# A change to a kernel

A Trainium2 kernel in raw Bass. Each change is traced through the code before it is run; then its result is given, and at the end why.

## The inputs

From the reference program:

~~~python
D_MODEL = 1024
BATCH = 1
SEQ = 256
DEPTH = 1
N_MEM = 256
D_MIX = D_MODEL
HEAD_DIM = 64
NSA_HEADS = 8
NSA_KV_HEADS = 2
NSA_WIDTH = NSA_HEADS * HEAD_DIM
NSA_KV_WIDTH = NSA_KV_HEADS * HEAD_DIM
CONV_WIDTH = D_MIX - NSA_WIDTH
CONV_K = 3
CMP_LEN = 32
CMP_STRIDE = 16
CMP_HIDDEN = 256
SEL_LEN = 64
N_SEL = 16
WINDOW = 512
Q_BLK = 128
ROPE_THETA = 10000.0
XATTN_HEADS = 4
XATTN_HEAD_DIM = D_MODEL // XATTN_HEADS
N_EXPERTS = 32
TOP_K = 4
D_FF = D_MODEL
SWIGLU_LIMIT = 7.0
SWIGLU_ALPHA = 1.702
MOE_BLK = 128
RMS_EPS = 1e-5
NEG_INF = -1e30
FORCED = 1e30
IN_SIZES = (NSA_WIDTH, NSA_KV_WIDTH, NSA_KV_WIDTH, NSA_KV_WIDTH, NSA_KV_WIDTH, NSA_KV_WIDTH, NSA_KV_WIDTH, 3 * NSA_HEADS, CONV_WIDTH, CONV_WIDTH, CONV_WIDTH)
IN_COLS = NSA_WIDTH + 6 * NSA_KV_WIDTH + 3 * NSA_HEADS + 3 * CONV_WIDTH
kernel_name = 'hymba_nsa_shortconv_moe_block'
~~~

The reference program's inputs, by name, type and shape:

~~~text
x: float32 [1, 256, 1024]
mem: float32 [1, 256, 1024]
positions: int32 [1, 256]
g_mix_norm: float32 [1, 1024]
w_mix_in: float32 [1, 1024, 2840]
cmp_pos_k: float32 [1, 32, 64]
cmp_pos_v: float32 [1, 32, 64]
cmp_w1_k: float32 [1, 2048, 256]
cmp_b1_k: float32 [1, 256]
cmp_w2_k: float32 [1, 256, 64]
cmp_w1_v: float32 [1, 2048, 256]
cmp_b1_v: float32 [1, 256]
cmp_w2_v: float32 [1, 256, 64]
conv_w: float32 [1, 3, 512]
g_nsa_out: float32 [1, 512]
g_conv_out: float32 [1, 512]
w_mix_out: float32 [1, 1024, 1024]
g_xattn_norm: float32 [1, 1024]
g_mem_norm: float32 [1, 1024]
w_xq: float32 [1, 1024, 1024]
w_xkv: float32 [1, 1024, 2048]
w_xo: float32 [1, 1024, 1024]
g_moe_norm: float32 [1, 1024]
w_router: float32 [1, 1024, 32]
b_router: float32 [1, 32]
w_gate_up: float32 [1, 32, 1024, 2048]
b_gate_up: float32 [1, 32, 2048]
w_down: float32 [1, 32, 1024, 1024]
b_down: float32 [1, 32, 1024]
g_final: float32 [1024]
~~~

## The kernel

This version passes the check below. Parts that the changes do not touch are left out, as marked.

~~~python
import numpy as np
import concourse.bass as bass
from concourse import mybir
from contextlib import ExitStack
F32 = mybir.dt.float32
F32R = mybir.dt.float32r
BF16 = mybir.dt.bfloat16
I32 = mybir.dt.int32
ALU = mybir.AluOpType
ACT = mybir.ActivationFunctionType
AX = mybir.AxisListType.X
P = 128
BANK = 512
D = 1024
S = 256
T = S // P
KC = D // P
# ... lines 18 to 26 left out
E = 32
FF = 1024
# ... lines 29 to 39 left out
R_MIX, R_XA, R_MEM, R_MOE, R_NSA, R_CNV, R_B1, R_CW, R_POS, R_END, R_XG = 0, 8, 16, 24, 32, 36, 40, 44, 56, 88, 88
def links(eng, default):
    count = {}
    def link(ins, sem=None):
        sem = default if sem is None else sem
# ... lines 45 to 49 left out
def trunk(nc, x, mem, positions, g_mix_norm, w_mix_in, cmp_pos_k, cmp_pos_v, cmp_w1_k, cmp_b1_k,
# ... lines 51 to 54 left out
    with ctx:
        def sb(name, shape, dt=F32):
            return ctx.enter_context(nc.sbuf_tensor(name, shape, dt))
        def sem(name):
            return ctx.enter_context(nc.semaphore(name))
        with ExitStack() as early:
            def parts(name, shape):
                return early.enter_context(nc.sbuf_tensor(name, shape, F32R))
            R_p = parts("R_p", [P, 24576])
            XM_p, MK_p = parts("XM_p", [P, 4096]), parts("MK_p", [P, 2048])
            convT_p = parts("convT_p", [P, 1024])
            A_p, H_p, XMT_p = parts("A_p", [P, 8192]), parts("H_p", [P, T * D]), parts("XMT_p", [P, 4096])
            QK_p = parts("QK_p", [P, 4096])
        R = sb("R", [P, 24576])
        XM = sb("XM", [P, 4096])
        MK = sb("MK", [P, KC, S])
        convT = sb("convT", [P, CC, S])
        A = sb("A", [P, 8192])
        H = sb("H", [P, T, D])
        XMT = sb("XMT", [P, 4096])
        QK = sb("QK", [P, 4096])
        for part, whole in ((QK_p, QK), (R_p, R), (XM_p, XM), (MK_p, MK), (convT_p, convT), (A_p, A), (H_p, H), (XMT_p, XMT)):
# ... lines 77 to 81 left out
        MV = mem_raw
        xtf, mtf = XMT[:, 0:2048], XMT[:, 2048:4096]
        XT = xtf.rearrange("p (k n) -> p k n", k=KC)
        ROW_AT = [(R, R_p, kc * ROWC) for kc in range(6)] + [(R, R_p, 22528), (A, A_p, ROWB * ROWC)]
# ... lines 86 to 89 left out
        w_o2 = R[:, 16384:24576].rearrange("p (h k n) -> p h k n", h=2, k=KC)
        tail = R[:, 16384:24576]
        w_a = A[:, :].rearrange("p (k n) -> p k n", k=KC)
# ... lines 93 to 95 left out
        prm = sb("prm", [P, R_END + KC])
# ... lines 97 to 107 left out
        QA, KA = QK[:, 0:2048], QK[:, 2048:4096]
# ... lines 109 to 130 left out
        xsf = XM[:, 0:2048]
        mkf = MK[:, :, :].rearrange("p a b -> p (a b)")
        x_hi = XS_p[:, :].rearrange("p (k n) -> p k n", k=KC)
        x_lo = XMT_p[:, 0:2048].rearrange("p (k n) -> p k n", k=KC)
        m_hi = XMT_p[:, 2048:4096].rearrange("p (k n) -> p k n", k=KC)
# ... lines 136 to 141 stand in the diff
        def raw(u):
            base, at = unit_raw(u)
            return base[:, at:at + BANK]
        def low(u):
# ... lines 146 to 157 stand in the diff
        u_sb = QA[:, 1024:2048].rearrange("p (t n) -> p t n", t=T)
        b_sb = xsf[:, 0:1024].rearrange("p (t n) -> p t n", t=T)
        conv_y = convT[:]
        sq = QA[:, 0:1024].rearrange("p (t c n) -> p t c n", t=T, c=4)
        early = R[:, 10240:12288]
# ... lines 163 to 186 left out
        U_FIRST = 2
        U_AT = {0: 6, 1: 3, 2: 5, 3: 4, 4: 4, 5: 4, 6: 4}
        U_AHEAD = 5
# ... lines 190 to 199 stand in the diff
        gcl, ucl, sgm, hmf, orow = (A[:, 5632 + 512 * i:6144 + 512 * i] for i in range(5))
        hTm = hmf.rearrange("p (c n) -> p c n", c=4)
        junk = [A[:, 5632:6656], A[:, 6656:7680]]
# ... lines 203 to 238 left out
        def bank(i, n=1):
            return ps[:, i * BANK:(i + n) * BANK]
# ... lines 241 to 243 left out
        pe_unit, act_uhi, dve_ulo = sem("pe_unit"), sem("act_uhi"), sem("dve_ulo")
# ... lines 245 to 249 left out
        ld_c1, ld_out, ld_xv, ld_xk, ld_q2, ld_o2 = (sem("ld_c1"), sem("ld_out"), sem("ld_xv"),
                                                            sem("ld_xk"), sem("ld_q2"), sem("ld_o2"))
        ld_bias, ld_end, ld_gain = sem("ld_bias"), sem("ld_end"), sem("ld_gain")
# ... lines 253 to 255 left out
        act_part, pool_res = sem("act_part"), sem("pool_res")
# ... lines 257 to 261 left out
        act_rows = sem("act_rows")
        dve_rem, act_trig = sem("dve_rem"), sem("act_trig")
# ... lines 264 to 272 stand in the diff
                                                         sem("dve_cp"), sem("pe_cpt"))
# ... lines 274 to 276 left out
        dve_sm = sem("dve_sm")
# ... lines 278 to 283 stand in the diff
        pe_lg, dve_ng, act_gx, dve_g, pe_cnt, dve_flg = (sem("pe_lg"), sem("dve_ng"), sem("act_gx"), sem("dve_g"),
# ... lines 285 to 304 left out
        CNV_GROUP = [(0, 2), (0, 2), (1, 3), (1, 3), (1, 3), (2, 3), (2, 3), (2, 3)]
# ... lines 306 to 311 stand in the diff
            return (FILLS * k + j) % RING
# ... lines 313 to 316 left out
        with nc.Block() as block:
            @block.sync
            def _(sp):
                sp.dma_start(gm_rows[:], g_mix_norm[0].rearrange("(k n) -> k n", n=P)).then_inc(ld_gain, 16)
                for t in range(T):
                    sp.dma_start(H[:, t, :], x_v[:, t, :]).then_inc(ld_x[t], 16)
                for kc in range(KC):
                    base, _, at = ROW_AT[kc]
                    sp.dma_start(base[:, at:at + ROWC], w_mix_in[0, kc * P:(kc + 1) * P, 0:ROWC]).then_inc(ld_row[ROW_GROUP[kc][0]], 16)
# ... lines 326 to 342 left out
                for kc in range(KC):
                    sp.dma_start(w_cnv[:, kc, :], w_mix_in[0, kc * P:(kc + 1) * P, ROWC:ROWC + 3 * CONVW]
                                 ).then_inc(ld_cnv[CNV_GROUP[kc][0]], 16)
                sp.wait_ge(pe_rk, KC)
                sp.dma_start(w_xv, chunked(w_xkv[0, :, D:2 * D])).then_inc(ld_xv, 16)
                for v, w in enumerate((cmp_w1_k, cmp_w1_v)):
                    sp.dma_start(w_c1[:, v, :, :], w[0].rearrange("(m p) n -> p m n", p=P)).then_inc(ld_c1, 16)
                sp.wait_ge(pe_hid, 1)
                sp.dma_start(w_a, chunked(w_xkv[0, :, 0:D])).then_inc(ld_xk, 16)
                sp.wait_ge(pe_unit, UNITS_V)
# ... lines 353 to 356 left out
                sp.dma_start(w_out[:, J:J + CC, :], chunked(w_mix_out[0, NSA:D, :])).then_inc(ld_out, 16)
                sp.wait_ge(pe_kT, 4)
                sp.dma_start(w_a, chunked(w_xq[0])).then_inc(ld_q2, 16)
                sp.wait_ge(pe_ss, 2)
# ... lines 361 to 370 stand in the diff
                    else:
                        f = (j - GU_FILLS) * 4 * P
                        src = w_down[0, e, f:f + 4 * P, :].rearrange("o (p c) n -> p (o c n)", c=4)
                    return sp.dma_start(ring[slot], src)
# ... lines 375 to 386 stand in the diff
                            sp.wait_ge(freed, n - RING + 1)
                        fill(slice(k, k + 1), j, ring_slot(k, j)).then_inc(arrived[ring_slot(k, j)], 16)
                sp.wait_ge(freed, FILLS * (E - 1))
                sp.dma_start(gfin, g_final.rearrange("(a n) -> a n", a=1).to_broadcast([P, D])).then_inc(ld_end, 16)
# ... lines 391 to 400 left out
                for t in range(T):
                    sp.wait_ge(f_out, t + 1)
                    sp.dma_start(out_v[:, t, :], H[:, t, :]).then_inc(st_out, 16)
                sp.wait_ge(st_out, 16 * T)
            @block.gpsimd
            def _(pool):
# ... lines 407 to 421 left out
                def weight_low(i):
                    c = MIX_ORDER[i]
                    pool.wait_ge(act_whi, i + 1)
                    nc.gpsimd.tensor_tensor(wo_lo[:, c, :], w_out[:, c, :], wo_hi[:, c, :], ALU.subtract).then_inc(pool_wlo, 1)
# ... lines 426 to 447 left out
                for n in (2, 1):
                    pool.wait_ge(act_part, 3 - n)
                    link(nc.gpsimd.tensor_tensor(b_raw[0:n * E], b_raw[0:n * E], b_prt[0:n * E], ALU.subtract), pool_res)
            @block.scalar
            def _(act):
                link = links(act, act_seq)
                def root(t, src, junk):
                    link(nc.scalar.activation(junk, src, ACT.Square, accum_out=ss[:, t:t + 1]))
                    return nc.scalar.activation(rst[:, t:t + 1], ss[:, t:t + 1], ACT.Sqrt, bias=eps[:], scale=1.0 / D)
# ... lines 457 to 460 left out
                def x_high(b):
# ... lines 462 to 464 left out
                    for a in range(2):
                        c = 2 * b + a
                        nc.scalar.activation(x_hi[:, c, :], bank(3 + 4 * (b % 2))[:, a * S:(a + 1) * S], ACT.Copy,
                                             scale=gmx[:, c:c + 1]).then_inc(act_xhi, 1)
                def row_high(kc):
                    act.wait_ge(ld_row[ROW_GROUP[kc][0]], 16 * ROW_GROUP[kc][1])
                    if kc >= ROWB:
                        act.wait_ge(pe_rk, kc - ROWB + 1)
                    base, _, at = ROW_AT[kc]
                    for n, w in ((0, BANK), (1, BANK), (2, ROWC - 2 * BANK)):
                        nc.scalar.copy(row_hi[kc % ROWB][:, n * BANK:n * BANK + w], base[:, at + n * BANK:at + n * BANK + w]
                                       ).then_inc(act_rhi, 1)
                def unit_high(u):
                    q, kc = u // KC, u % KC
                    if q < 3:
# ... lines 480 to 490 stand in the diff
                row_high(1)
# ... lines 492 to 495 left out
                for t in range(T):
                    act.wait_ge(ld_x[t], 16)
                    root(t, H[:, t, :], early_junk).then_inc(act_sqrt, 1)
                    row_high(4 + t)
                act.wait_ge(ld_mem, 32)
                for t in range(T):
                    root(2 + t, mem_raw[:, t, :], early_junk).then_inc(act_sqrt, 1)
# ... lines 503 to 512 left out
                def rows_out(t):
                    pr = bank(4 * t, 3)
                    nc.scalar.copy(kraw[:, t], pr[:, NSA:NSA + 768].rearrange("p (k n) -> p k n", k=3)[:, :, 0:P]).then_inc(act_rows, 1)
                    nc.scalar.activation(vrow[:, t, :, :], pr[:, 640:1408].rearrange("p (k n) -> p k n", k=3)[:, :, 0:P],
                                         ACT.Copy, scale=rst[:, t:t + 1]).then_inc(act_rows, 1)
# ... lines 518 to 530 left out
                act.wait_ge(pe_unit, 2 * KC)
                for t in range(T):
                    nc.scalar.activation(u_sb[:, t, :], bank(UNIT_BANKS[1][t]), ACT.Copy, scale=rst[:, t:t + 1]).then_inc(act_cb, 1)
                    unit_high(19 + t)
                def mem_high(b):
                    act.wait_ge(pe_xmT, 4 + b + 1)
                    for a in range(2):
                        c = 2 * b + a
                        nc.scalar.activation(m_hi[:, c, :], bank((0, 4, 2, 6)[b])[:, a * S:(a + 1) * S], ACT.Copy,
                                             scale=prm[:, R_MEM + c:R_MEM + c + 1]).then_inc(act_xhi, 1)
                def taps_first(i):
# ... lines 542 to 545 left out
                    nc.scalar.activation(conv_y[:, i, :], uT, ACT.Copy, scale=prm[:, R_CW + 8 + i:R_CW + 8 + i + 1]).then_inc(act_cy, 1)
# ... lines 547 to 553 left out
                unit_high(23)
# ... lines 555 to 557 left out
                for u in range(24, 28):
                    unit_high(u)
# ... lines 560 to 566 stand in the diff
                for u in range(28, UNITS_X + U_FIRST + U_AHEAD):
                    unit_high(u)
# ... lines 569 to 571 left out
                for c in range(CC):
                    nc.scalar.activation(mix_hi[1][:, c, :], conv_y[:, c, :], ACT.Copy,
                                         scale=prm[:, R_CNV + c:R_CNV + c + 1]).then_inc(act_thi, 1)
                def kv_out(i):
                    q, t = i // T, i % T
                    act.wait_ge(pe_unit, (q + 4) * KC)
                    dst = MV if q < 2 else k_rows
                    nc.scalar.activation(dst[:, t, (q % 2) * BANK:(q % 2 + 1) * BANK], bank(UNIT_BANKS[3 + q][t]), ACT.Copy,
                                         scale=rst[:, 2 + t:3 + t]).then_inc(act_kv, 1)
# ... lines 581 to 598 left out
                def hidden_out():
                    act.wait_ge(pe_hid, 1)
                    nc.scalar.copy(hid, bank(3)[:, 0:CHID]).then_inc(act_hid, 1)
                def hidden_exp():
                    act.wait_ge(dve_hx, 1)
                    nc.scalar.activation(hy, hy, ACT.Exp, scale=-2.0 * 0.7978845608028654).then_inc(act_hs, 1)
# ... lines 605 to 618 left out
                def o_high(t):
                    act.wait_ge(pe_pv, t + 1)
                    o = bank(7 if t == 0 else 3).rearrange("p (j n) -> p j n", j=J)
                    for j in range(J):
                        nc.scalar.activation(mix_hi[0][:, j, t * P:(t + 1) * P], o[:, j, :], ACT.Copy,
                                             scale=prm[:, R_NSA + j:R_NSA + j + 1]).then_inc(act_thi, 1)
# ... lines 625 to 654 left out
                        weight_high(i)
                        i += 1
# ... lines 657 to 669 stand in the diff
                        ins = nc.scalar.activation(XT[:, c, t * P:(t + 1) * P], bank(4 * t + 1)[:, (c - 4) * P:(c - 3) * P],
                                                   ACT.Copy, scale=prm[:, row + c:row + c + 1])
# ... lines 672 to 684 stand in the diff
                    act.wait_ge(dve_m2, t + 1)
                    act.wait_ge(pe_two, TWO["qT", t])
                    for h in range(XH):
                        nc.scalar.activation(P2[:, t, h, :], bank(4 * t + 2, 2)[:, h * S:(h + 1) * S], ACT.Exp,
                                             bias=cnm[:, XH * t + h:XH * t + h + 1], scale=XD ** -0.5,
                                             accum_out=csm[:, XH * t + h:XH * t + h + 1]).then_inc(act_e2, 1)
                second("qT", 1, 5, qo_second(1))
                def pv_second(t):
                    act.wait_ge(pe_two, TWO["pv", t])
                    act.wait_ge(dve_sum2, t + 1)
                    for h in (2, 3):
# ... lines 696 to 711 stand in the diff
                for t in range(T):
                    act.wait_ge(dve_h2, 2 * t + 2)
                    act.wait_ge(pe_two, TWO["oT", t])
                    root(t, H[:, t, :], early_junk).then_inc(act_rt, 1)
                    second_gain("h2T", t, R_MOE)
# ... lines 717 to 720 left out
                nc.scalar.copy(hmf, bank(X_BANK)).then_inc(m_xr, 1)
                def expert(k):
                    act.wait_ge(m_gcl, k + 1)
                    nc.scalar.activation(sgm, gcl, ACT.Sigmoid, scale=ALPHA).then_inc(m_sg, 1)
                    if k + 1 < E:
                        act.wait_ge(m_gath, k + 2)
                        nc.scalar.copy(hmf, bank(X_BANK)).then_inc(m_xr, 1)
                    act.wait_ge(m_tr, k + 1)
                    nc.scalar.copy(hmf, bank(O_BANK)).then_inc(m_hT, 1)
                    act.wait_ge(freed, FILLS * (k + 1))
                    nc.scalar.copy(orow, bank(O_BANK)).then_inc(m_o, 1)
# ... lines 732 to 735 left out
                with act.If(more > 0):
                    with act.Fori(0, ROUNDS - 1) as r:
                        on = act.value_load(flg[0:1, bass.ds(r + 1, 1)], min_val=0, max_val=1)
                        with act.If(on > 0):
                            with act.Fori(0, E) as e:
                                act.wait_ge(g_gath, r * (2 * E) + e * 2 + 1)
                                nc.scalar.copy(hmf, bank(X_BANK)).then_inc(g_sg, 1)
                                act.wait_ge(g_gcl, r * E + e + 1)
                                nc.scalar.activation(sgm, gcl, ACT.Sigmoid, scale=ALPHA).then_inc(g_sg, 1)
                                act.wait_ge(g_tr, r * E + e + 1)
                                nc.scalar.copy(hmf, bank(O_BANK)).then_inc(g_hT, 1)
                                act.wait_ge(g_freed, r * (E * FILLS) + e * FILLS + FILLS + SPARE)
                                nc.scalar.copy(orow, bank(O_BANK)).then_inc(g_o, 1)
# ... lines 749 to 756 left out
            def _(dve):
# ... lines 758 to 762 left out
                def x_low(b):
                    for a in range(2):
                        c = 2 * b + a
                        dve.wait_ge(act_xhi, 2 * b + 2)
                        V.scalar_tensor_tensor(x_lo[:, c, :], bank(3 + 4 * (b % 2))[:, a * S:(a + 1) * S], gmx[:, c:c + 1],
                                               x_hi[:, c, :], ALU.mult, ALU.subtract).then_inc(dve_xlo, 1)
                def row_low(kc):
                    base, part, at = ROW_AT[kc]
                    for n, w in ((0, BANK), (1, BANK), (2, ROWC - 2 * BANK)):
                        dve.wait_ge(act_rhi, 3 * kc + n + 1)
                        V.tensor_tensor(part[:, at + n * BANK:at + n * BANK + w], base[:, at + n * BANK:at + n * BANK + w],
# ... lines 774 to 780 stand in the diff
                row_low(1)
# ... lines 782 to 886 left out
                def conv_low():
                    dve.wait_ge(act_cy, CC + 1)
                    for c in range(CC):
                        dve.wait_ge(act_thi, c + 1)
                        V.scalar_tensor_tensor(mix_lo[1][:, c, :], conv_y[:, c, :], prm[:, R_CNV + c:R_CNV + c + 1],
# ... lines 892 to 898 stand in the diff
                            for g in range(G):
                                V.tensor_tensor(
                                    blk[i * HD:(i + 1) * HD, v, 8 * mh:8 * mh + 8, g * NCMP:(g + 1) * NCMP].rearrange("p m c -> p c m"),
                                    rows[:, g, mh:mh + NCMP, :, i],
# ... lines 903 to 909 stand in the diff
                                             [P, 2, 2, 2 * NCMP]), ALU.add))
# ... lines 911 to 913 left out
                    link(V.tensor_scalar(hy, hy, -50.0, None, ALU.max), dve_hx)
                def hidden_gelu():
                    dve.wait_ge(act_hs, 1)
# ... lines 917 to 1022 left out
                dve.wait_ge(act_sst, 1)
# ... lines 1024 to 1030 stand in the diff
                    dve.wait_ge(pe_two, TWO[what, t])
                    V.tensor_tensor(XT[:, 0:4, t * P:(t + 1) * P], bank(4 * t).rearrange("p (c n) -> p c n", c=4),
                                    prm[:, row:row + 4].unsqueeze(2).to_broadcast([P, 4, P]), ALU.mult).then_inc(dve_two, 1)
                def first(what, t, b, dst):
                    dve.wait_ge(pe_two, TWO[what, t])
                    V.tensor_copy(dst, bank(b)).then_inc(dve_two, 1)
                def reciprocal_root(t, i):
                    dve.wait_ge(act_rt, T * i + t + 1)
# ... lines 1039 to 1044 stand in the diff
                def max2(t):
                    dve.wait_ge(pe_s2, t + 1)
                    c = slice(XH * t, XH * (t + 1))
                    link(V.tensor_reduce(cnm[:, c], bank(4 * t + 2, 2).rearrange("p (h n) -> p h n", h=XH), AX, ALU.max,
                                         negate=True))
                    link(V.tensor_scalar(cnm[:, c], cnm[:, c], XD ** -0.5, None, ALU.mult), dve_m2)
# ... lines 1051 to 1060 stand in the diff
                max2(1)
                def pv_first(t):
# ... lines 1063 to 1065 left out
                    dve.wait_ge(pe_two, TWO["pv", t])
                    V.tensor_tensor(XS[:, t, 0:BANK].rearrange("p (h n) -> p h n", h=2),
# ... lines 1068 to 1079 stand in the diff
                        hn = H[:, t, n * BANK:(n + 1) * BANK]
                        link(V.tensor_tensor(hn, hn, bank(4 * t + 2 + n), ALU.add), dve_h2)
                    first_gain("h2T", t, R_MOE)
# ... lines 1083 to 1203 left out
            def _(pe):
                mm = nc.tensor.matmul
# ... lines 1206 to 1220 left out
                def split_mm(o, hi, lo, whi, wlo, kc):
                    mm(o, hi, whi, start=(kc == 0), stop=False)
                    mm(o, lo, whi, start=False, stop=False)
                    return mm(o, hi, wlo, start=False, stop=(kc == KC - 1))
                def rows(kc):
                    pe.wait_ge(dve_xlo, kc + 1)
                    _, part, at = ROW_AT[kc]
# ... lines 1228 to 1254 left out
                def unit(u):
                    q, kc = u // KC, u % KC
                    hi, lo = (x_hi, x_lo) if q < 3 else (m_hi, m_lo)
# ... lines 1258 to 1261 left out
                    last.then_inc(pe_unit, 1)
# ... lines 1263 to 1297 left out
                        tr(bank(4 * (j // 2))[:, (j % 2) * S + t * P:(j % 2) * S + (t + 1) * P], qrot[:, t, j * P:(j + 1) * P])
# ... lines 1299 to 1305 stand in the diff
                            for i in range(2):
                                last = mm(bank(b)[i * HD:(i + 1) * HD, g * S + t * P:g * S + (t + 1) * P],
                                          src[:, t, 0, g * HD:(g + 1) * HD], ident[:], start=True, stop=True)
                    last.then_inc(pe_cT, 1)
# ... lines 1310 to 1317 left out
                pe.wait_ge(act_qkT, 3)
# ... lines 1319 to 1360 left out
                def hidden():
# ... lines 1362 to 1364 left out
                    for m in range(8):
                        for h in range(2):
                            for v in range(2):
                                q = 64 * h + 32 * v
                                last = mm(bank(3)[q:q + 32, 0:CHID], blk[:, v, 8 * h + m], w_c1[:, v, 8 * h + m, :],
                                          start=(m == 0), stop=(m == 7), skip_group_check=True)
                    last.then_inc(pe_hid, 1)
                def hidden_transposes():
                    pe.wait_ge(act_hid, 1)
                    pe.wait_ge(dve_blk, 19)
# ... lines 1375 to 1381 stand in the diff
                    for g in range(G):
                        for c in range(2):
                            mm(bank(7)[g * HD:(g + 1) * HD, 128:128 + NCMP], w_c2[:, 0, c, :], hT[:, 0, c, g * NCMP:(g + 1) * NCMP],
# ... lines 1385 to 1392 left out
                def cmp_scores():
                    pe.wait_ge(dve_ckv, 2)
                    for t in range(T):
                        for j in range(J):
                            for g in range(G):
                                gp = slice(g * HD, (g + 1) * HD)
                                at = 384 + t * 60 + j * 15
# ... lines 1400 to 1426 left out
                def mix_out(t, part):
                    high, low = mix_hi[part], mix_lo[part]
# ... lines 1429 to 1454 left out
                at = [0, U_FIRST]
# ... lines 1456 to 1459 left out
                for n in range(T * J):
                    lo, hi = at[n + 1], at[n + 2]
# ... lines 1462 to 1484 left out
                    if n == 7:
# ... lines 1486 to 1490 left out
                        mix_out(0, 1).then_inc(pe_mo, 1)
# ... lines 1492 to 1495 left out
                mix_out(1, 1).then_inc(pe_mo, 1)
# ... lines 1497 to 1501 left out
                mix_out(0, 0).then_inc(pe_mo, 1)
                o_sums()
                pe.wait_ge(dve_tlo, CC + 2 * J)
                mix_out(1, 0).then_inc(pe_mo, 1)
                def halves(t):
                    return bank(4 * t), bank(4 * t + 1)
                def eight_transposes(what, t, src):
                    for c in range(KC):
# ... lines 1510 to 1542 stand in the diff
                        for c in range(2):
                            last = mm(bank(4 * t + 2, 2)[:, h * S:(h + 1) * S], qo2[:, t, 2 * h + c, :], KT[:, 2 * h + c, :],
# ... lines 1545 to 1547 left out
                ready("q", 1)
                eight_transposes("qT", 1, XS[:, 1, :])
                scores2(1)
                def p2_transposes(t):
# ... lines 1552 to 1556 left out
                    last.then_inc(pe_two, 1)
                def pv2(t):
                    ready("pT", t)
                    for h in range(XH):
                        for m in range(2):
                            last = mm(bank(4 * t + 2, 2)[:, h * XD:(h + 1) * XD], P2T[:, t, h, m, :],
                                      MV[:, m, h * XD:(h + 1) * XD], start=(m == 0), stop=(m == 1))
                    last.then_inc(pe_two, 1)
                p2_transposes(0)
                pv2(0)
                p2_transposes(1)
# ... lines 1568 to 1584 stand in the diff
                        last = mm(bank(4 * t + 2)[:, 0:E], XT[:, kc, t * P:(t + 1) * P], w_rt[:, kc, :],
                                  start=(kc == 0), stop=(kc == KC - 1))
# ... lines 1587 to 1599 left out
                mm(bank(3)[:, 0:E], tri, gt[:, 0, :], start=True, stop=True).then_inc(pe_cnt, 1)
                mm(bank(7)[:, 0:E], ones[:, 0:1].to_broadcast([P, P]), gt[:, 0, :], start=True, stop=False)
                pe.wait_ge(dve_g, 2)
                mm(bank(7)[:, 0:E], tri, gt[:, 1, :], start=False, stop=True).then_inc(pe_cnt, 1)
# ... lines 1604 to 1754 left out
~~~

## The check

Each version is built for the chip and then run in the instruction-level simulator with its race detector on. The run must end, and the outputs must be finite and agree with the reference within bounds. A version can fail by a data race, a semaphore race, a deadlock, NaN or inf, wrong values, a read of memory that it has not written, or a refusal by the build. The simulator fills memory that was never written with NaN and refuses most reads of bytes that still belong to an earlier tile. The race detector takes semaphore waits and drains, with what follows from them, as order. Queue order serves between TensorE's matmuls and transposes, except in the row-tile case below; on another engine it does not order a compute instruction's write after an earlier compute instruction's read, whatever the distance. It also counts as data races, when nothing orders them, two engines on one PSUM bank and 32-partition quadrant, reads included; two matmuls from different row tiles of one tiling mode into one bank and quadrant; and two Pool instructions in which different Q7 cores both read or both write the same 16 partitions, the cores being counted from each operand's start partition. A wait on an engine's compute instruction covers its earlier compute instructions. Most reads of SBUF or PSUM bytes last written under another tensor's name are refused, padding included.

## Change 1, to the kernel above

~~~diff
--- before.py
+++ after.py
@@ -136,6 +136,10 @@
         m_lo = MV_p.rearrange("p (k n) -> p k n", k=KC)
         def unit_raw(u):
             q, kc = u // KC, u % KC
+            if u >= UNITS_O:
+                return R, 16384 + (q - 9) * 4096 + kc * BANK
+            if u >= UNITS:
+                return A, kc * D + (q - 7) * BANK
             if q < 3:
                 return R, 10240 + kc * 3 * CONVW + (0, 2, 1)[q] * CONVW
             return (R if q < 5 else A), kc * D + ((q - 3) % 2) * BANK
@@ -146,12 +150,15 @@
             base, at = unit_raw(u)
             return (R_p if base is R else A_p)[:, at:at + BANK]
         def high(u):
+            if u >= UNITS:
+                at = (12288, 4096)[(u // KC + 1) % 2] + u % KC * BANK
+                return R_p[:, at:at + BANK]
             i = u % 4 if u < UNITS_X else u % HIB
             return (R_p[:, 8192 + i * BANK:8192 + (i + 1) * BANK] if i < 4
                     else XMT_p[:, (i - 4) * BANK:(i - 3) * BANK])
         def slot_free(u):
             return u - 3 if u < UNITS_X + 4 else max(u - HIB + 1, UNITS_X)
-        UNITS_X, UNITS_V, UNITS = 3 * KC, 5 * KC, 7 * KC
+        UNITS_X, UNITS_V, UNITS, UNITS_O = 3 * KC, 5 * KC, 7 * KC, 9 * KC
         UNIT_BANKS = [(3, 7), (2, 6), (1, 5), (3, 7), (2, 6), (2, 6), (2, 6)]
         cvw = convT[:].rearrange("p c n -> p (c n)")
         kraw = cvw[:, 0:768].rearrange("p (t k n) -> p t k n", t=T, k=3)
@@ -190,10 +197,15 @@
         KV_AFTER = {0: 0, 2: 2, 4: 4, 6: 6}
         assert U_FIRST + sum(U_AT.values()) == 4 * KC
         P2 = xsf.rearrange("p (t h n) -> p t h n", t=T, h=XH)
-        qo2 = mtf.rearrange("p (t c n) -> p t c n", t=T, c=KC)
+        qo2 = QA[:, :].rearrange("p (t c n) -> p t c n", t=T, c=KC)
+        h_hi = XMT_p[:, 0:2048].rearrange("p (k n) -> p k n", k=KC)
+        h_lo = XMT_p[:, 2048:4096].rearrange("p (k n) -> p k n", k=KC)
+        o_hi = XMT_p[:, 2048:4096].rearrange("p (t c n) -> p t c n", t=T, c=KC)
+        o_lo = QK_p[:, 2048:4096].rearrange("p (t c n) -> p t c n", t=T, c=KC)
+        sq_junk = [QK[:, 2048 + t * D:2048 + (t + 1) * D] for t in range(T)]
         P2T = xtf.rearrange("p (t h m n) -> p t h m n", t=T, h=XH, m=2)
-        ring = ([QK[:, :]] + [R[:, f * 4096:(f + 1) * 4096] for f in range(4)] + [XM[:, :]]
-                + [R[:, f * 4096:(f + 1) * 4096] for f in (4, 5)] + [A[:, 0:4096], XMT[:, :]])
+        R_slot = [R[:, f * 4096:(f + 1) * 4096] for f in range(6)]
+        ring = [R_slot[0], R_slot[2], A[:, 0:4096], XM[:, :], R_slot[3], R_slot[4], R_slot[1], R_slot[5], QK[:, :], XMT[:, :]]
         BW = 2 * FF + D
         b_raw = A[0:96, 0:BW]
         b_prt = A[0:96, 4096:4096 + BW // 2].bitcast(BF16)
@@ -264,9 +276,9 @@
         dve_cnv, dve_kT = sem("dve_cnv"), sem("dve_kT")
         act_cy = sem("act_cy")
         act_whi, pool_wlo, act_thi, dve_tlo = sem("act_whi"), sem("pool_wlo"), sem("act_thi"), sem("dve_tlo")
-        pe_qkT, act_qkT = sem("pe_qkT"), sem("act_qkT")
+        act_qkT = sem("act_qkT")
         pe_cT, dve_blk = sem("pe_cT"), sem("dve_blk")
-        pe_hid, act_hid, pe_hidT, dve_hx, act_hs, dve_hT = (sem("pe_hid"), sem("act_hid"), sem("pe_hidT"),
+        pe_hid, act_hid, dve_hx, act_hs, dve_hT = (sem("pe_hid"), sem("act_hid"),
                                                            sem("dve_hx"), sem("act_hs"), sem("dve_hT"))
         pe_ckv, dve_ckv = sem("pe_ckv"), sem("dve_ckv")
         pe_cs, dve_cx, act_ce, dve_cp, pe_cpt = (sem("pe_cs"), sem("dve_cx"), sem("act_ce"),
@@ -278,6 +290,7 @@
         pe_pv, act_osq = sem("pe_pv"), sem("act_osq")
         pe_ss, act_sst, pe_mo, dve_h1 = sem("pe_ss"), sem("act_sst"), sem("pe_mo"), sem("dve_h1")
         pe_two, dve_two, act_two = sem("pe_two"), sem("dve_two"), sem("act_two")
+        act_sp, dve_sp = sem("act_sp"), sem("dve_sp")
         act_rt, dve_rt = sem("act_rt"), sem("dve_rt")
         pe_s2, dve_m2, act_e2, dve_sum2 = sem("pe_s2"), sem("dve_m2"), sem("act_e2"), sem("dve_sum2")
         pe_xo, dve_h2 = sem("pe_xo"), sem("dve_h2")
@@ -306,6 +319,8 @@
         TWO = {x: n + 1 for n, x in enumerate([
             ("h1T", 0), ("h1T", 1), ("q", 0), ("qT", 0), ("q", 1), ("qT", 1), ("pT", 0), ("pv", 0),
             ("pT", 1), ("oT", 0), ("pv", 1), ("oT", 1), ("h2T", 0), ("h2T", 1)])}
+        EVICT = {x: n + 1 for n, x in enumerate(x for x in TWO if x[0] not in ("h1T", "oT"))}
+        SPLIT = {("h1T", 0): 0, ("h1T", 1): 2, ("oT", 0): 4, ("oT", 1): 6}
         def chunked(w):
             return w.rearrange("(k p) n -> p k n", p=P)
         def ring_slot(k, j):
@@ -361,10 +376,6 @@
                 sp.wait_ge(pe_mo, 2 * T)
                 for n in range(2):
                     sp.dma_start(w_o2[:, n], chunked(w_xo[0, :, n * BANK:(n + 1) * BANK])).then_inc(ld_o2, 16)
-                sp.wait_ge(pe_two, TWO["q", 1])
-                for part in range(3):
-                    sp.dma_start(b_raw[part * E:(part + 1) * E, 0:2 * FF], b_gate_up[0]).then_inc(ld_bias, 16)
-                    sp.dma_start(b_raw[part * E:(part + 1) * E, 2 * FF:BW], b_down[0]).then_inc(ld_bias, 16)
                 def fill(e, j, slot):
                     if j < GU_FILLS:
                         src = w_gate_up[0, e, j * 2 * P:(j + 1) * 2 * P, :].rearrange("o (p c) n -> p (o c n)", c=2)
@@ -375,12 +386,16 @@
                 for k in range(E):
                     for j in range(FILLS):
                         n = FILLS * k + j
-                        if n == 5:
+                        if n == 2:
+                            sp.wait_ge(pe_two, TWO["q", 1])
+                            for part in range(3):
+                                sp.dma_start(b_raw[part * E:(part + 1) * E, 0:2 * FF], b_gate_up[0]).then_inc(ld_bias, 16)
+                                sp.dma_start(b_raw[part * E:(part + 1) * E, 2 * FF:BW], b_down[0]).then_inc(ld_bias, 16)
+                            sp.wait_ge(act_part, 3)
+                        if n == 3:
                             sp.wait_ge(pe_two, TWO["oT", 1])
-                        if n in (6, 7):
-                            sp.wait_ge(pe_xo, n - 3)
-                        if n == 8:
-                            sp.wait_ge(act_part, 3)
+                        if n in (4, 6):
+                            sp.wait_ge(pe_xo, n // 2 + 1)
                         if n == 9:
                             sp.wait_ge(pe_lg, T)
                         if n >= RING:
@@ -480,11 +495,20 @@
                         act.wait_ge(ld_cnv[CNV_GROUP[kc][0]], 16 * CNV_GROUP[kc][1])
                     elif q < 5:
                         act.wait_ge(ld_xv, 16)
+                    elif q < 7:
+                        act.wait_ge(ld_xk, 16)
+                    elif q < 9:
+                        act.wait_ge(ld_q2, 16)
+                        act.wait_ge(pe_mo, T)
                     else:
-                        act.wait_ge(ld_xk, 16)
-                    if u >= 4:
+                        act.wait_ge(ld_o2, 16 * (q - 8))
+                        act.wait_ge(pe_unit, UNITS + q - 8)
+                    if 4 <= u < UNITS:
                         act.wait_ge(pe_unit, slot_free(u))
-                    nc.scalar.copy(high(u), raw(u)).then_inc(act_uhi, 1)
+                    if q in (7, 8):
+                        nc.scalar.activation(high(u), raw(u), ACT.Copy, scale=prm[:, R_XA + kc:R_XA + kc + 1]).then_inc(act_uhi, 1)
+                    else:
+                        nc.scalar.copy(high(u), raw(u)).then_inc(act_uhi, 1)
                 x_high(0)
                 row_high(0)
                 x_high(1)
@@ -560,7 +584,7 @@
                 act.wait_ge(pe_unit, UNITS_X)
                 for t in range(T):
                     nc.scalar.activation(b_sb[:, t, :], bank(UNIT_BANKS[2][t]), ACT.Copy, scale=rst[:, t:t + 1]).then_inc(act_cb, 1)
-                act.wait_ge(pe_qkT, 1)
+                act.wait_ge(pe_cT, 1)
                 nc.scalar.copy(qT[:, 0:2, :].rearrange("p a n -> p (a n)"), bank(0)).then_inc(act_qkT, 1)
                 nc.scalar.copy(qT[:, 2:4, :].rearrange("p a n -> p (a n)"), bank(4)).then_inc(act_qkT, 1)
                 nc.scalar.copy(kT.rearrange("p a n -> p (a n)"), bank(2)).then_inc(act_qkT, 1)
@@ -657,13 +681,21 @@
                 act.wait_ge(pe_ss, 1)
                 nc.scalar.activation(gsr[:, 0:2], bank(3)[:, 0:2], ACT.Sqrt, bias=eps[:], scale=1.0 / CONVW).then_inc(act_sst, 1)
                 pt_out(T * J - 1)
+                for u in range(UNITS, UNITS + 2):
+                    unit_high(u)
                 o_high(1)
                 o_square(1)
+                for u in range(UNITS + 2, UNITS + 4):
+                    unit_high(u)
                 act.wait_ge(pe_ss, 2)
                 nc.scalar.activation(gsr[:, 2:4], bank(2)[:, 0:2], ACT.Sqrt, bias=eps[:], scale=1.0 / NSA).then_inc(act_sst, 1)
                 def second(what, t, b, dst, scale=None):
                     act.wait_ge(pe_two, TWO[what, t])
                     nc.scalar.activation(dst, bank(b), ACT.Copy, scale=1.0 if scale is None else scale).then_inc(act_two, 1)
+                def split_high(what, t, dst):
+                    act.wait_ge(pe_two, TWO[what, t])
+                    for h in range(2):
+                        nc.scalar.copy(dst[:, 4 * h:4 * h + 4, :], bank(4 * t + h).rearrange("p (c n) -> p c n", c=4)).then_inc(act_sp, 1)
                 def second_gain(what, t, row):
                     act.wait_ge(pe_two, TWO[what, t])
                     for c in range(4, KC):
@@ -672,13 +704,19 @@
                     ins.then_inc(act_two, 1)
                 def qo_second(t):
                     return qo2[:, t, 4:8, :].rearrange("p c n -> p (c n)")
+                for u in range(UNITS + 4, UNITS + 8):
+                    unit_high(u)
                 for t in range(T):
                     act.wait_ge(dve_h1, T + t + 1)
-                    root(t, H[:, t, :], mtf[:, t * D:(t + 1) * D]).then_inc(act_rt, 1)
-                    second_gain("h1T", t, R_XA)
+                    root(t, H[:, t, :], sq_junk[t]).then_inc(act_rt, 1)
+                    split_high("h1T", t, h_hi[:, :, t * P:(t + 1) * P])
+                    for u in range(UNITS + 8 + 4 * t, UNITS + 12 + 4 * t):
+                        unit_high(u)
                 act.wait_ge(dve_rt, 1)
                 second("q", 0, 3, XS[:, 0, BANK:D], rst[:, 0:1])
                 second("qT", 0, 1, qo_second(0))
+                for u in range(UNITS_O, UNITS_O + 4):
+                    unit_high(u)
                 act.wait_ge(dve_rt, 2)
                 second("q", 1, 7, XS[:, 1, BANK:D], rst[:, 1:2])
                 def exps2(t):
@@ -696,16 +734,26 @@
                         ins = nc.scalar.activation(XS[:, t, h * XD:(h + 1) * XD], bank(4 * t + 3)[:, (h - 2) * XD:(h - 1) * XD],
                                                    ACT.Copy, scale=csm[:, XH * t + h:XH * t + h + 1])
                     ins.then_inc(act_two, 1)
+                for u in range(UNITS_O + 4, UNITS_O + 8):
+                    unit_high(u)
                 exps2(0)
+                for u in range(UNITS_O + 8, UNITS_O + 10):
+                    unit_high(u)
                 second("pT", 0, 1, P2T[:, 0, 2:4].rearrange("p h m n -> p (h m n)"))
                 exps2(1)
+                for u in range(UNITS_O + 10, UNITS_O + 12):
+                    unit_high(u)
+                pv_second(0)
+                second("pT", 1, 5, P2T[:, 1, 2:4].rearrange("p h m n -> p (h m n)"))
+                for u in range(UNITS_O + 12, UNITS_O + 14):
+                    unit_high(u)
+                split_high("oT", 0, o_hi[:, 0])
+                pv_second(1)
+                for u in range(UNITS_O + 14, UNITS_O + 16):
+                    unit_high(u)
+                split_high("oT", 1, o_hi[:, 1])
                 act.wait_ge(ld_bias, 16 * 6)
                 nc.scalar.copy(b_prt, b_raw).then_inc(act_part, 1)
-                pv_second(0)
-                second("pT", 1, 5, P2T[:, 1, 2:4].rearrange("p h m n -> p (h m n)"))
-                second("oT", 0, 1, qo_second(0))
-                pv_second(1)
-                second("oT", 1, 5, qo_second(1))
                 for n in (2, 1):
                     act.wait_ge(pool_res, 3 - n)
                     nc.scalar.copy(b_prt[0:n * E], b_raw[0:n * E]).then_inc(act_part, 1)
@@ -774,7 +822,11 @@
                                         row_hi[kc % ROWB][:, n * BANK:n * BANK + w], ALU.subtract).then_inc(dve_rlo, 1)
                 def unit_low(u):
                     dve.wait_ge(act_uhi, u + 1)
-                    V.tensor_tensor(low(u), raw(u), high(u), ALU.subtract).then_inc(dve_ulo, 1)
+                    if UNITS <= u < UNITS_O:
+                        V.scalar_tensor_tensor(low(u), raw(u), prm[:, R_XA + u % KC:R_XA + u % KC + 1], high(u),
+                                               ALU.mult, ALU.subtract).then_inc(dve_ulo, 1)
+                    else:
+                        V.tensor_tensor(low(u), raw(u), high(u), ALU.subtract).then_inc(dve_ulo, 1)
                 x_low(0)
                 row_low(0)
                 x_low(1)
@@ -892,7 +944,7 @@
                                                mix_hi[1][:, c, :], ALU.mult, ALU.subtract).then_inc(dve_tlo, 1)
                 def blocks(v):
                     dve.wait_ge(pool_cst, 6)
-                    dve.wait_ge(pe_cT, v + 1)
+                    dve.wait_ge(pe_cT, v + 2)
                     for i in range(2):
                         rows = bank(6 - 2 * v)[i * HD:(i + 1) * HD, :].rearrange("p (g c m i) -> p g c m i", g=G, m=8, i=2)
                         for mh in range(2):
@@ -903,7 +955,7 @@
                                     prm[i * HD:(i + 1) * HD, R_POS + 16 * v + 8 * mh:R_POS + 16 * v + 8 * mh + 8
                                         ].unsqueeze(1).to_broadcast([HD, NCMP, 8]), ALU.add).then_inc(dve_blk, 1)
                 def hidden():
-                    dve.wait_ge(pe_hidT, 1)
+                    dve.wait_ge(pe_hid, 2)
                     link(V.tensor_tensor(hx.rearrange("p (c v n) -> p v c n", v=2, c=2),
                                          bank(7)[:, 0:128].rearrange("p (c v n) -> p v c n", v=2, c=2)[:, :, :, 0:2 * NCMP],
                                          prm[:, R_B1:R_B1 + 4].rearrange("p (v c) -> p v c", v=2).unsqueeze(3).to_broadcast(
@@ -1024,7 +1076,11 @@
                 link(V.reciprocal(gsr[:, 0:2], gsr[:, 0:2]))
                 conv_rows(0)
                 conv_rows(1)
+                for u in range(UNITS, UNITS + 2):
+                    unit_low(u)
                 o_low(1)
+                for u in range(UNITS + 2, UNITS + 4):
+                    unit_low(u)
                 dve.wait_ge(act_sst, 2)
                 link(V.reciprocal(gsr[:, 2:4], gsr[:, 2:4]))
                 def first_gain(what, t, row):
@@ -1039,6 +1095,11 @@
                     link(V.reciprocal(rst[:, t:t + 1], rst[:, t:t + 1]), dve_rt)
                 def qo_first(t):
                     return qo2[:, t, 0:4, :].rearrange("p c n -> p (c n)")
+                def split_low(what, t, high, low):
+                    for h in range(2):
+                        dve.wait_ge(act_sp, SPLIT[what, t] + h + 1)
+                        V.tensor_tensor(low[:, 4 * h:4 * h + 4, :], bank(4 * t + h).rearrange("p (c n) -> p c n", c=4),
+                                        high[:, 4 * h:4 * h + 4, :], ALU.subtract).then_inc(dve_sp, 1)
                 def q_rows(t):
                     dve.wait_ge(pe_two, TWO["q", t])
                     V.tensor_scalar(XS[:, t, 0:BANK], bank(4 * t + 2), rst[:, t:t + 1], None, ALU.mult).then_inc(dve_two, 1)
@@ -1051,10 +1112,17 @@
                 for t in range(T):
                     dve.wait_ge(pe_mo, T + t + 1)
                     add_rows(t, MIX_BANKS[0][t], gsr[:, 2 + t:3 + t], dve_h1)
-                    first_gain("h1T", t, R_XA)
+                    if t == 0:
+                        for u in range(UNITS + 4, UNITS + 8):
+                            unit_low(u)
+                    split_low("h1T", t, h_hi[:, :, t * P:(t + 1) * P], h_lo[:, :, t * P:(t + 1) * P])
                     reciprocal_root(t, 0)
+                    for u in range(UNITS + 8 + 4 * t, UNITS + 12 + 4 * t):
+                        unit_low(u)
                 q_rows(0)
                 first("qT", 0, 0, qo_first(0))
+                for u in range(UNITS_O, UNITS_O + 4):
+                    unit_low(u)
                 q_rows(1)
                 first("qT", 1, 4, qo_first(1))
                 max2(0)
@@ -1068,12 +1136,20 @@
                                     bank(4 * t + 2).rearrange("p (h n) -> p h n", h=2),
                                     csm[:, XH * t:XH * t + 2].unsqueeze(2).to_broadcast([P, 2, XD]), ALU.mult
                                     ).then_inc(dve_two, 1)
+                for u in range(UNITS_O + 4, UNITS_O + 10):
+                    unit_low(u)
                 first("pT", 0, 0, P2T[:, 0, 0:2].rearrange("p h m n -> p (h m n)"))
+                for u in range(UNITS_O + 10, UNITS_O + 12):
+                    unit_low(u)
                 pv_first(0)
                 first("pT", 1, 4, P2T[:, 1, 0:2].rearrange("p h m n -> p (h m n)"))
-                first("oT", 0, 0, qo_first(0))
+                for u in range(UNITS_O + 12, UNITS_O + 14):
+                    unit_low(u)
+                split_low("oT", 0, o_hi[:, 0], o_lo[:, 0])
                 pv_first(1)
-                first("oT", 1, 4, qo_first(1))
+                for u in range(UNITS_O + 14, UNITS_O + 16):
+                    unit_low(u)
+                split_low("oT", 1, o_hi[:, 1], o_lo[:, 1])
                 for t in range(T):
                     for n in range(2):
                         dve.wait_ge(pe_xo, 2 * t + n + 1)
@@ -1299,7 +1375,7 @@
                 for kd in range(2):
                     for t in range(T):
                         last = tr(bank(2)[:, kd * S + t * P:kd * S + (t + 1) * P], krot[:, t, 1 + kd, :])
-                last.then_inc(pe_qkT, 1)
+                last.then_inc(pe_cT, 1)
                 def cmp_transposes(b, src):
                     for g in range(G):
                         for t in range(T):
@@ -1375,7 +1451,7 @@
                     for c in range(2):
                         last = mm(bank(7)[:, c * 64:(c + 1) * 64], hid[:, c * P:(c + 1) * P], fold.rearrange("p v n -> p (v n)"),
                                   start=True, stop=True)
-                    last.then_inc(pe_hidT, 1)
+                    last.then_inc(pe_hid, 1)
                 def cmp_kv():
                     pe.wait_ge(dve_hT, 1)
                     pe.wait_ge(ld_misc, 64)
@@ -1510,33 +1586,31 @@
                         last = tr(bank(4 * t + c // 4)[:, (c % 4) * P:(c % 4 + 1) * P], src[:, c * P:(c + 1) * P])
                     last.then_inc(pe_two, 1)
                 def ready(what, t):
-                    pe.wait_ge(dve_two, TWO[what, t])
-                    pe.wait_ge(act_two, TWO[what, t])
-                def half_rows(t, n, lhs, w):
+                    pe.wait_ge(dve_two, EVICT[what, t])
+                    pe.wait_ge(act_two, EVICT[what, t])
+                def half_rows(what, t, n):
                     for c in range(KC):
-                        last = mm(bank(4 * t + 2 + n), lhs(c), w(c, n), start=(c == 0), stop=(c == KC - 1))
+                        u = (UNITS if what == "h1T" else UNITS_O) + n * KC + c
+                        if c % 4 == 0:
+                            pe.wait_ge(dve_sp, SPLIT[what, t] + c // 4 + 1)
+                        if t == 0:
+                            pe.wait_ge(dve_ulo, u + 1)
+                        if what == "h1T":
+                            hi, lo = h_hi[:, c, t * P:(t + 1) * P], h_lo[:, c, t * P:(t + 1) * P]
+                        else:
+                            hi, lo = o_hi[:, t, c, :], o_lo[:, t, c, :]
+                        last = split_mm(bank(4 * t + 2 + n), hi, lo, high(u), low(u), c)
                     return last
-                def wq(c, n):
-                    return w_a[:, c, n * BANK:(n + 1) * BANK]
-                def wo(c, n):
-                    return w_o2[:, n, c, :]
-                def ht(t):
-                    return lambda c: XT[:, c, t * P:(t + 1) * P]
-                def ot(t):
-                    return lambda c: qo2[:, t, c, :]
                 pe.wait_ge(dve_h1, T + 1)
                 eight_transposes("h1T", 0, H[:, 0, :])
-                ready("h1T", 0)
-                pe.wait_ge(ld_q2, 16)
-                half_rows(0, 0, ht(0), wq)
+                half_rows("h1T", 0, 0)
                 pe.wait_ge(dve_h1, T + 2)
                 eight_transposes("h1T", 1, H[:, 1, :])
-                half_rows(0, 1, ht(0), wq).then_inc(pe_two, 1)
-                ready("h1T", 1)
-                half_rows(1, 0, ht(1), wq)
+                half_rows("h1T", 0, 1).then_inc(pe_two, 1)
+                half_rows("h1T", 1, 0).then_inc(pe_unit, 1)
                 ready("q", 0)
                 eight_transposes("qT", 0, XS[:, 0, :])
-                half_rows(1, 1, ht(1), wq).then_inc(pe_two, 1)
+                half_rows("h1T", 1, 1).then_inc(pe_two, 1)
                 def scores2(t):
                     ready("qT", t)
                     for h in range(XH):
@@ -1568,17 +1642,14 @@
                 ready("pv", 0)
                 eight_transposes("oT", 0, XS[:, 0, :])
                 pv2(1)
-                pe.wait_ge(ld_o2, 32)
-                ready("oT", 0)
-                half_rows(0, 0, ot(0), wo).then_inc(pe_xo, 1)
+                half_rows("oT", 0, 0).then_inc(pe_xo, 1)
                 ready("pv", 1)
                 eight_transposes("oT", 1, XS[:, 1, :])
-                half_rows(0, 1, ot(0), wo).then_inc(pe_xo, 1)
-                ready("oT", 1)
-                half_rows(1, 0, ot(1), wo).then_inc(pe_xo, 1)
+                half_rows("oT", 0, 1).then_inc(pe_xo, 1)
+                half_rows("oT", 1, 0).then_inc(pe_xo, 1)
                 pe.wait_ge(dve_h2, 2)
                 eight_transposes("h2T", 0, H[:, 0, :])
-                half_rows(1, 1, ot(1), wo).then_inc(pe_xo, 1)
+                half_rows("oT", 1, 1).then_inc(pe_xo, 1)
                 def router(t):
                     ready("h2T", t)
                     for kc in range(KC):
~~~

### Trace

**1. The diff, hunk by hunk.**
- `unit_raw`, `high`: new units 56..71 (raw in A) and 72..87 (raw in R from 16384), with highs in `R_p` at 12288 or 4096. `UNITS_O` = 72.
- Views: `qo2` moves to QA. `h_hi`, `h_lo`, `o_hi`, `o_lo` and `sq_junk` are new, and `ring` is permuted.
- Semaphores: `pe_qkT` and `pe_hidT` are folded into `pe_cT` and `pe_hid`. `act_sp` and `dve_sp` are new.
- Tables: `EVICT`, `SPLIT`.
- Sync: the bias load moves to n == 2, and the fill waits change.
- Scalar: unit loads gain waits on `ld_q2`, `ld_o2`, `pe_mo` and `pe_unit`. `split_high` is new.
- Vector: scaled `unit_low`, `split_low`, shifted `pe_cT` and `pe_hid` thresholds.
- Tensor: `half_rows` uses `split_mm`, and one tile increments `pe_unit`.

**2. Addresses of the new units.** For u = 56, q = 7: raw is A[0:512], and high is R_p at 12288 because (7+1)%2 = 0. For u = 64, q = 8: raw is A[512:1024], high at 4096. For u = 72, q = 9: raw R 16384, high 12288. For u = 80, q = 10: raw R 20480, high 4096. For u = 87: raw 24064:24576, high 7680:8192. `w_o2` has layout (h k n), so n·4096 + k·512 agrees with the raw address. All stay in bounds. Lows go in place under `R_p` or `A_p`, the names that the matmuls read.

**3. Folded semaphores.** The query and key transposes now make `pe_cT` 1, which the scalar queue awaits. `blocks(v)` waits for v + 2, that is 2 and 3, after the two `cmp_transposes`. `pe_hid` is 1 after `hidden` and 2 after the fold; the vector queue waits for 2. These counts agree.

**4. Eviction counts.** `EVICT` gives q0 = 1, qT0 = 2, q1 = 3, qT1 = 4, pT0 = 5, pv0 = 6, pT1 = 7, pv1 = 8, h2T = 9 and 10. The vector queue issues q, qT, q, qT, pT, pv, pT, pv in that order, and so does the scalar queue. `SPLIT` gives thresholds 1,2 / 3,4 / 5,6 / 7,8, two increments per split. They match.

**5. Buffers of the splits.** Does `P2T` overwrite `h_hi` too early? Its first write waits for `TWO["pT", 0]` = 7, and the tensor queue has by then finished all `h1T` matmuls. `o_hi` replaces `h_lo` only after `TWO["oT", 0]` = 10. `o_lo` replaces `sq_junk`; the junk write precedes `act_rt`, on which `reciprocal_root` waits. `split_low` reads banks 4t and 4t+1 while matmuls write 4t+2 and 4t+3, so no bank is shared. Who used KA, and R 12288:16384, before these writes is in omitted lines and is not decided here.

**6. Ring fills.** n = 4, 5 (R 12288, 16384) wait for `pe_xo` 3, after the last reader of q = 9. n = 6, 7 wait for 4, after q = 10. n = 2 (A) waits for `act_part` 3, after the bias split. n = 3 (XM) waits for `oT` 1. The bias split waits for no ring fill, so n = 2 makes no cycle by itself. The place of `gfin` is omitted, so its overlap with the permuted last fills stays undecided.

**7. First q pass.** Lows 56..63 are produced by the third `pe_mo`, and `half_rows("h1T", 0, 0)` waits for `dve_ulo` 57..64. Lows 64..71 follow splits 0 and 1; `half_rows("h1T", 0, 1)` is placed after both transposes, so they can complete. This pass makes progress.

**8. Wait on the w_o2 load.** The sync queue issues two DMAs back to back:
`sp.dma_start(w_o2[:, n], ...).then_inc(ld_o2, 16)` for n = 0 and 1. Nothing stands between them. The new scalar wait is
`act.wait_ge(ld_o2, 16 * (q - 8))`.
For q = 9, u = 72..79, it asks for 16 of an eventual 32. Is 16 a proof that the n = 0 half has landed? "DMA: Bandwidth & Descriptors" in the Trainium skill says that a DMA's engines finish independently, and that with two in flight on one semaphore the later one's early increments can fill the count before the earlier has landed. Eight increments from each transfer satisfy this wait. The same issuing queue gives no completion order.

The replaced code waited for `ld_o2, 32` in full, so this exposure is new. Does another wait cover it? The scalar queue has waited for `pe_mo` 2, `dve_h1` 4 and `pe_unit` 57; none comes from either DMA. The next sync wait on this path, `TWO["q", 1]`, concerns neither transfer. `unit_high(72)` then reads R[16384:16896] on a count that different increments can meet. The neighbouring tables confirm the hazard is live: `CNV_GROUP` has each wait ask for its group's whole count (2 or 3 transfers), never a prefix.

**9. Count of pe_unit.** The next wait in that branch is `act.wait_ge(pe_unit, UNITS + q - 8)`. Units 0..55 give 56. `half_rows("h1T", 1, 0).then_inc(pe_unit, 1)` gives 57, which q = 9 needs. For q = 10 the threshold is 58. `half_rows("h1T", 1, 1)` increments `pe_two`, and no printed instruction adds a second one to `pe_unit`. The scalar queue would stop at u = 80, after `exps2(0)`. It then never reaches `second("pT", 0, ...)`, the tensor queue's `ready("pT", 0)` is unmet, and the vector queue stops in `unit_low(80)`. That is a hang, on the printed lines, met eight units later than step 8.

**10. Remaining operands.** `scalar_tensor_tensor` with a [P, 1] scale from `prm` and two SBUF inputs starts all of them at partition 0. The activation copy takes its scale the same way. Scalar and vector may both read PSUM. Nothing illegal appears.

**11. Weighing.** Two faults stand. The prefix wait on `ld_o2` is ambiguous on every schedule, since two unordered transfers raise one semaphore, and it is met first, at u = 72. The unmet count of 58 follows at u = 80 and would hang the run if the earlier one were not reported. The forecast is a semaphore race on `ld_o2`, with the hang as the main alternative.

Verdict before the run: it fails with a semaphore race (chance of passing: 4 in 100).

### Result

The version failed with a semaphore race.

~~~text
SemaphoreRace: Activation (I-1154) waits for semaphore $132 ld_o2 >= 16, which can be met by SP (I-106) (incremented it to 16) and also by SP (I-107) (incremented it to 32): on hardware the wait may pass after either.
~~~

## Trying a fix

Step 8 found this fault: Activation's I-1154 is the wait on `ld_o2` for 16, and SP's I-106 and I-107 are the two `w_o2` loads. The wait must count both, 32. Step 9's threshold of 58 on `pe_unit` must become 57, the last count printed lines supply.

~~~diff
--- before.py
+++ after.py
@@ -502,6 +502,6 @@
                         act.wait_ge(pe_mo, T)
                     else:
-                        act.wait_ge(ld_o2, 16 * (q - 8))
-                        act.wait_ge(pe_unit, UNITS + q - 8)
+                        act.wait_ge(ld_o2, 32)
+                        act.wait_ge(pe_unit, UNITS + 1)
                     if 4 <= u < UNITS:
                         act.wait_ge(pe_unit, slot_free(u))
~~~

At 32 both loads have landed, and neither waits for a unit copy. At 57 the highs of q = 7 are free. Those of q = 8 are free because `second("q", 1, ...)` stands before unit 80 and waits for `TWO["q", 1]`, raised by `half_rows("h1T", 1, 1)`; no further semaphore is needed. The main remaining risk is a hidden conflict over R 12288:16384, KA, or the place of `gfin` in the permuted ring. Passing is more likely than not. Chance of passing: 77 in 100.

The patched version passed the check.

The run confirms the pair of thresholds, with no chip run; neither was tested alone. The patch cures the fault. It gives up copying the first half of `w_o2` while the second loads; a semaphore per half would keep that. The forecast's "neither waits for a unit copy" is false: both loads wait for `pe_mo` 4, which needs `o_high(1)`, queued after `unit_high` of 56 and 57. Neither waits for a copy of q = 9.

## Why change 1 failed

The rule comes from the message and from "DMA: Bandwidth & Descriptors": a partial count on a semaphore shared by two DMAs in flight does not say which one has landed. Before the change the tensor queue's `pe.wait_ge(ld_o2, 32)` protected the readers of `w_o2`. A chip would be exposed too: the skill page reports stale partitions on trn2 from such sharing. This kernel was not run on one.

The trace in hindsight. The forecast was right, decided by step 8, although that step counts `pe_unit` 57 among the waits already passed: it stands after the wait on `ld_o2`.

Step 7 is false in "Lows 56..63 are produced by the third `pe_mo`": the vector queue issues 56..59 earlier, but 60..63 only after `pe_mo`'s count of 3 has released `add_rows` for t = 0. Its conclusion of progress stands.

Step 9 recounts correctly. The patched version lacks this second fault, since it asks for 57; the hang itself was not run.

Steps 5 and 6 left earlier users of KA and R and the place of `gfin` open on omitted lines; the passing check reports nothing there.

To carry over. When a change splits a wait on a load semaphore into prefixes, check whether the loads sharing it can be in flight together; if they can, no count on it short of their full sum proves that any one has landed. Recount the increments of every other semaphore given a new threshold.
